# A change to a kernel

A Trainium2 kernel in Tile. Each change is traced through the code before it is run; then its result is given, and at the end why.

## The inputs

From the reference program:

~~~python
D_MODEL = 1024
BATCH = 1
SEQ = 256
DEPTH = 2
N_MIXERS = 2
N_POOL_LAYERS = (DEPTH + 1) // 2
N_DN_LAYERS = DEPTH // 2
RMS_EPS = 1e-6
POOL_WINDOWS = (2, 4, 8, 16)
POOL_GROUPS = len(POOL_WINDOWS)
POOL_GROUP_DIM = D_MODEL // POOL_GROUPS
DN_HEAD_DIM = 128
DN_HEADS = D_MODEL // DN_HEAD_DIM
DN_KEY_DIM = DN_HEADS * DN_HEAD_DIM
DN_CONV = 4
DN_CHUNK = 64
DN_IN_DIM = 4 * DN_KEY_DIM + 2 * DN_HEADS
DENSE_FF = 2816
N_EXPERTS = 8
TOP_K = 2
EXPERT_FF = 3584
DEPTH_2 = 1
MEM_LEN = 256
HD = 64
SB_HEADS = 8
FOX_HEADS = 8
MEM_HEADS = 4
MEM_HD = 128
D_SB = SB_HEADS * HD
D_FOX = FOX_HEADS * HD
D_MEM = MEM_HEADS * MEM_HD
N_BRANCH = 3
D_FF = 4 * D_MODEL
BLOCK_Q = 128
EPS = 1e-6
NEG_INF = -1e30
SPLITS = (D_SB, D_SB, D_SB, D_FOX, D_FOX, D_FOX, FOX_HEADS, D_MEM, N_BRANCH * D_MODEL)
D_IN = sum(SPLITS)
_drawn_inputs = setup_inputs
def setup_inputs(seed=0):
    out = dict(first_inputs(seed))
    for name, value in second_inputs(seed + 1).items():
        if name != "x":
            out[name + "_2"] = value
    return out
def setup_inputs(seed=0):
    import zlib
    import numpy as np
    out = dict(_drawn_inputs(seed))
    spreads = {}
    factors = {'g_mix_norm_2': 5.423,
     'g_mem_norm_2': 8.0,
     'g_fox_q_2': 8.0,
     'g_fox_k_2': 8.0,
     'g_mem_q_2': 8.0,
     'g_mem_k_2': 8.0,
     'g_mlp_norm_2': 9.36}
    for name, (base, spread) in spreads.items():
        noise = np.random.default_rng([zlib.crc32(name.encode()), seed]).standard_normal(out[name].shape)
        drawn = base * np.exp(spread * noise) if base else spread * noise
        out[name] = __import__('jax').numpy.asarray(drawn.astype(out[name].dtype))
    for name, factor in factors.items():
        out[name] = (out[name] * factor).astype(out[name].dtype)
    return out
~~~

## The kernel

This version passes the check below. Parts that the changes do not touch are left out, as marked.

~~~python
import math
from contextlib import ExitStack, contextmanager, nullcontext
import numpy as np
import concourse.bass as bass
import concourse.tile as tile
from concourse import mybir
from concourse._compat import with_exitstack
F32 = mybir.dt.float32
F32R = mybir.dt.float32r
BF16 = mybir.dt.bfloat16
I32 = mybir.dt.int32
AF = mybir.ActivationFunctionType
OP = mybir.AluOpType
AX = mybir.AxisListType
PSUM = bass.MemoryType.PSUM
# ... lines 16 to 84 left out
        u += [tblk(w, OFF_SBQ + b * 128), tblk(w, OFF_SBK + b * 128)]
    u += nat(OFF_SBV)
    for c0 in (OFF_FQ, OFF_FK, OFF_FV, OFF_MQ):
        u += nat(c0)
    u += branch(0, "w_branch_sb_2")
    u += branch(1, "w_branch_fox_2")
    u += branch(2, "w_branch_mem_2")
    u += [nrow("w_out_2", k, 0, D) for k in range(KD)]
    u += ffn_units(16, lambda i: [tblk("w_ff_up_2", (2 * i + r) * 128) for r in range(2)],
                   "w_ff_down_2")
    return u
def unit_cols(u):
    kind = u[1]
    if kind == "t":
        return u[3] * u[4]
    if kind == "n":
        return u[4] * u[5]
    if kind == "g":
        return 512
    return u[5]
def pack_tiles(units, cap, first=()):
    tiles, cur, n = [], [], 0
    for u in units:
        c = unit_cols(u)
        if n + c > (first[len(tiles)] if len(tiles) < len(first) else cap):
            tiles.append((cur, n))
            cur, n = [], 0
        cur.append(u)
        n += c
    tiles.append((cur, n))
    return tiles
def lay_unit(inp, u):
    w = inp[u[0]][0]
    kind = u[1]
    if kind == "t":
        _, _, c0, k, n = u
        return w[:k * 128, c0:c0 + n].reshape(k, 128, n).transpose(1, 0, 2).reshape(128, k * n)
    if kind == "n":
        _, _, r0, c0, n, k = u
        return w[r0 * 128:(r0 + k) * 128, c0:c0 + n].reshape(k, 128, n).transpose(1, 0, 2).reshape(128, k * n)
    if kind == "g":
        return w[u[2]].reshape(2, 128, 256).transpose(1, 0, 2).reshape(128, 512)
    _, _, e, r, c0, n = u
    return w[e, r * 128:(r + 1) * 128, c0:c0 + n]
def lay_stream(inp, units, cap, first=()):
    tiles = pack_tiles(units, cap, first)
    out = np.empty(128 * sum(n for _, n in tiles), np.float32)
    o = 0
    for us, n in tiles:
        blk = out[o:o + 128 * n].reshape(128, n)
        c = 0
        for u in us:
            m = unit_cols(u)
            blk[:, c:c + m] = lay_unit(inp, u)
            c += m
        o += 128 * n
    return out
def const_cols():
    p = np.arange(128)[:, None]
    f = np.arange(128)[None, :]
    parts = {}
    parts["ident"] = (p == f)
    parts["tri"] = (p <= f)
    parts["tris"] = (p < f)
    parts["low"] = (p >= f)
    parts["ones"] = np.ones((128, 128))
    parts["ones2"] = (p // 64 == f // 64)
    parts["negi"] = np.where(p <= f, 0.0, NEG)
    parts["negs"] = np.where(p < f, 0.0, NEG)
    parts["negc"] = np.where(p >= f, 0.0, NEG)
    parts["iota"] = f + 0 * p
    for s in (1, 2, 4, 8, 16, 32, 64):
        parts["lv%d" % s] = ((p // s) == (f // s) + 1) & ((p // (2 * s)) == (f // (2 * s)))
    parts["m1t"] = ((f // 1) == (p // 1) + 1) & ((p // 2) == (f // 2))
    parts["lt8"] = np.broadcast_to((np.arange(8)[None, :] < np.arange(8)[:, None]).reshape(1, 64), (128, 64))
    icnt = np.zeros((128, 8))
    for g, w in enumerate((2, 4, 8, 16)):
        for t in range(2):
            icnt[:, t * 4 + g] = 1.0 / np.minimum(np.arange(t * 128, t * 128 + 128) + 1, w)
    parts["icnt"] = icnt
# ... lines 165 to 172 stand in the diff
    out = np.zeros((128, 4, 2, 256), np.float32)
    for g, w in enumerate((2, 4, 8, 16)):
        cnt = np.minimum(t + 1, w)
        for sc in range(2):
            d = t - (s + sc * 128)
            out[:, g, sc] = ((d >= 0) & (d < w)) * 1.0 - (d == 0) * cnt
    return out.reshape(128, 2048)
def small_cols(inp):
    parts = {}
    parts["conv"] = inp["dn_conv_w"][0].reshape(4, 24, 128).transpose(2, 1, 0).reshape(128, 96)
    parts["ng"] = inp["dn_norm_g"][0].reshape(128, 1)
    fq = inp["g_fox_q_2"][0]
    fk = inp["g_fox_k_2"][0]
    parts["fqg"] = np.concatenate([fq, fq]).reshape(128, 1)
    parts["fkg"] = np.concatenate([fk, fk]).reshape(128, 1)
    parts["mqg"] = inp["g_mem_q_2"][0].reshape(128, 1)
    parts["mkg"] = inp["g_mem_k_2"][0].reshape(128, 1)
    parts["rw"] = inp["moe_router_w"][0].reshape(KD, 128, NE).transpose(1, 0, 2).reshape(128, KD * NE)
    for n, a in (("dtb", "dn_dt_bias"), ("alog", "dn_a_log"), ("rb", "moe_router_b"), ("bf", "b_forget_2")):
        parts[n] = np.broadcast_to(inp[a][0].reshape(1, 8), (128, 8))
    return parts
SMALL_COLS = [("conv", 96), ("ng", 1), ("fqg", 1), ("fkg", 1), ("mqg", 1), ("mkg", 1),
              ("dtb", 8), ("alog", 8), ("rb", 8), ("bf", 8), ("rw", 64)]
def lay_inputs(inputs):
    inp = {k: np.asarray(v) for k, v in inputs.items()}
    rows = np.stack([inp["norm_mix_g"][0], inp["norm_ffn_g"][0], inp["norm_mix_g"][1], inp["norm_ffn_g"][1],
                     inp["final_norm_g"], inp["pool_scale"][0], inp["g_mem_norm_2"][0],
                     inp["g_mix_norm_2"][0], inp["g_mlp_norm_2"][0]])
    sm = small_cols(inp)
    return {
        "x": np.ascontiguousarray(inp["x"][0]),
        "mem": np.ascontiguousarray(inp["mem_2"][0]),
        "rows": np.ascontiguousarray(rows),
        "g0": np.ascontiguousarray(inp["norm_mix_g"][0].reshape(KD, 128).T),
        "small": np.ascontiguousarray(np.concatenate([sm[n] for n, _ in SMALL_COLS], axis=1)),
        "cst": np.concatenate([v for v in const_cols().values()], axis=1),
        "band": band_const(),
        "slots": slot_const(),
        "w_first": lay_stream(inp, plan_first(), RAW_D),
        "w_moe": lay_stream(inp, plan_moe(), RAW_M),
        "w_second": lay_stream(inp, plan_second(), RAW_D),
    }
CH = [(r, c) for r in range(2) for c in range(2)]
def cs(c):
    return slice(c * 128, (c + 1) * 128)
class Stream:
    def __init__(self, kb, units, src, cap, first=()):
        self.kb, self.src, self.cap = kb, src, cap
        self.raw = None
        self.tiles = pack_tiles(units, cap, first)
        self.units = units
        self.where = []
        for i, (us, n) in enumerate(self.tiles):
            c = 0
            for u in us:
                self.where.append((i, c))
                c += unit_cols(u)
        self.offs = [0]
        for _, n in self.tiles:
            self.offs.append(self.offs[-1] + n)
        self.loaded = {}
        self.next_load = 0
        self.i = 0
    def pool(self, i):
        return self.raw[i % len(self.raw)] if isinstance(self.raw, list) else self.raw
    def load(self, pieces=1):
        i = self.next_load
        if i >= len(self.tiles):
            return
        n = self.tiles[i][1]
        r = self.pool(i).tile([128, self.cap], F32, name="raw")
        step = n // pieces
        for c in range(0, n, step):
            ap = bass.AP(tensor=self.src.tensor, offset=self.src.offset + self.offs[i] * 128 + c,
                         ap=[[n, 128], [1, step]])
            self.kb.nc.sync.dma_start(r[:, c:c + step], ap)
        self.loaded[i] = r
        self.next_load += 1
    def plain(self, expect=None):
        u = self.units[self.i]
        assert expect is None or u[0] == expect, (u, expect)
        t, c = self.where[self.i]
        self.i += 1
        while self.next_load <= t:
            self.load()
        return self.loaded[t][:, c:c + unit_cols(u)]
    def nxt(self, expect=None, gain=None):
        nc = self.kb.nc
        n = unit_cols(self.units[self.i])
        raw = self.plain(expect)
        hi = self.kb.wsp.tile([128, 1024], F32R, name="whi")
        lo = self.kb.wsp.tile([128, 1024], F32R, name="wlo")
        with self.kb.held():
            if gain is None:
                nc.scalar.copy(hi[:, :n], raw)
                nc.vector.tensor_tensor(lo[:, :n], raw, hi[:, :n].bitcast(F32), op=OP.subtract)
            else:
                nc.scalar.activation(hi[:, :n], raw, AF.Copy, scale=gain)
                nc.vector.scalar_tensor_tensor(lo[:, :n], raw, gain, hi[:, :n].bitcast(F32),
                                               op0=OP.mult, op1=OP.subtract)
        return hi, lo
class Slab:
    def __init__(self, pool):
        self.t = pool.tile([128, RAW_M], F32, name="raw")
        self.end, self.tags = 0, {}
    def tile(self, shape, dtype, name, tag=None, bufs=1):
        n = int(np.prod(shape[1:]))
        spots = self.tags.setdefault(tag or name, [])
        if len(spots) < bufs:
            spots.append(self.end)
            self.end += n
            assert self.end <= RAW_M
        else:
            spots.append(spots.pop(0))
        a = self.t[:, spots[-1]:spots[-1] + n]
        if dtype != F32:
            a = a.bitcast(dtype)
        if len(shape) == 3:
            a = a.rearrange("p (a b) -> p a b", a=shape[1])
        return a
class KB:
    def __init__(self, ctx, tc, I, out):
        self.ctx, self.tc, self.I, self.out = ctx, tc, I, out
        self.nc = tc.nc
        self.r, self.sts, self.sqs = {}, {}, {}
        self.pins = [None, None, 0]
    def pool(self, name, bufs=1, **kw):
        return self.tc.tile_pool(name=name, bufs=bufs, reuse_waits="tile", **kw)
    def setup(self, wsp):
        nc, I = self.nc, self.I
        enter, pool = self.ctx.enter_context, self.pool
        self.cp = enter(pool("consts"))
        self.hp = enter(pool("hres"))
        self.gp = enter(pool("gp"))
        self.sp = enter(pool("small", 2))
        self.rxs = ExitStack()
        self.rx = self.rxs.enter_context(pool("rx", 4, side="right"))
        self.wsps = ExitStack()
        self.wsp = self.wsps.enter_context(pool("wsp", wsp, side="right"))
        self.h = self.hp.tile([128, 2, D], F32, name="h")
        x = I["x"].rearrange("(c p) d -> p c d", p=128)
        for c in range(2):
            nc.sync.dma_start(self.h[:, c], x[:, c])
        self.g0 = self.cp.tile([128, KD], F32, name="g0")
        nc.sync.dma_start(self.g0, I["g0"])
        cc = const_cols()
        n = sum(v.shape[1] for v in cc.values())
        ct = self.cp.tile([128, n], F32, name="cst")
        nc.sync.dma_start(ct[:, :128], I["cst"][:, :128])
        self.C = {}
        o = 0
        for k, v in cc.items():
            self.C[k] = ct[:, o:o + v.shape[1]]
            o += v.shape[1]
        m = sum(w for _, w in SMALL_COLS)
        st = self.cp.tile([128, m], F32, name="smallc")
        o = 0
# ... lines 330 to 337 stand in the diff
        def rest():
            nc.sync.dma_start(ct[:, 128:], I["cst"][:, 128:])
            nc.sync.dma_start(st, I["small"])
            nc.sync.dma_start(slots, I["slots"])
        self.rest = rest
    def start(self):
        self.st.load(self.st.tiles[0][1] // 1024)
    def row(self, i):
        g = self.gp.tile([128, D], F32, name="grow", bufs=2)
        r = self.I["rows"]
        self.nc.sync.dma_start(g, bass.AP(tensor=r.tensor, offset=r.offset + i * D, ap=[[0, 128], [1, D]]))
        return g
    def mm3(self, out, l, r, first, last):
        mm = self.nc.tensor.matmul
        mm(out, l[0], r[0], start=first, stop=False)
        mm(out, l[0], r[1], start=False, stop=False)
        mm(out, l[1], r[0], start=False, stop=last)
    def split_ps(self, hi, lo, ps):
        self.last_hi = self.nc.scalar.copy(hi, ps)
        self.last_lo = self.nc.vector.tensor_tensor(lo, ps, hi.bitcast(F32), op=OP.subtract)
    def hold(self, act, dve, units):
        self.pins = [act, dve, units]
    def first(self, ins, others):
        for o in others:
            self.tc.add_manual_dep(o.ins, ins.ins.name,
                                   mybir.DependencyInfo(mybir.DependencyClass.NoSync, mybir.DependencyReason.DATA),
                                   reason="order of the chain")
    def soon(self, n):
        return self.tc.high_priority(offset=n) if n else nullcontext()
    @contextmanager
    def held(self):
        if self.pins[2] <= 0:
            yield
            return
        self.pins[2] -= 1
        with self.tc.issue_after(self.pins[0].ins), self.tc.issue_after(self.pins[1].ins):
            yield
    @contextmanager
    def behind(self, last=None):
        hi, lo = last or (self.last_hi, self.last_lo)
        with self.tc.issue_after(hi.ins), self.tc.issue_after(lo.ins):
            yield
    def guess(self, y, x):
        self.nc.vector.tensor_scalar(y.bitcast(I32), x.bitcast(I32), -0.5, float(0x5F3759DF), op0=OP.mult, op1=OP.add)
    def rsqrt(self, x, pool, cols, name="rq"):
        V = self.nc.vector
        t = pool.tile([128, cols], F32, name=name + "t")
        y = pool.tile([128, cols], F32, name=name)
        self.guess(y, x)
        for _ in range(3):
            V.tensor_tensor(t, y, y, op=OP.mult)
            V.scalar_tensor_tensor(t, t, -0.5, x, op0=OP.mult, op1=OP.mult)
            V.scalar_tensor_tensor(y, t, 1.5, y, op0=OP.add, op1=OP.mult)
        return y
    def rsqrt1(self, x, name):
        V, pool = self.nc.vector, self.sp
        m = pool.tile([128, 1], F32, name=name + "m")
        t = pool.tile([128, 1], F32, name=name + "t")
        y = pool.tile([128, 1], F32, name=name)
        self.guess(y, x)
        V.tensor_scalar(m, x, -0.5, None, op0=OP.mult)
        for _ in range(3):
            V.scalar_tensor_tensor(t, y, m, y, op0=OP.mult, op1=OP.mult)
            V.scalar_tensor_tensor(y, t, 1.5, y, op0=OP.add, op1=OP.mult)
        return y
    def sumsq(self, x, c, name="ss"):
        s = self.sp.tile([128, 2], F32, name=name)
        for i in range(2):
            self.sqs[c, i] = self.square(x[:, c, i * 512:(i + 1) * 512], s[:, i:i + 1])
        return s
    def square(self, x, out, pool=None):
        j = pool.tile([128, 512], F32, name="junk2", bufs=2) if pool else self.gp.tile([128, 512], F32, name="junk")
        self.last_sq = self.nc.scalar.activation(j, x, AF.Square, scale=1.0 / 32, accum_out=out)
        return self.last_sq
    def hsum(self, x, c, r=None):
        s = self.sumsq(x, c)
        t = self.sp.tile([128, 1], F32, name="st")
        self.sts[c] = self.nc.vector.scalar_tensor_tensor(t, s[:, 0:1], EPS, s[:, 1:2], op0=OP.add, op1=OP.add)
        (self.r if r is None else r)[c] = self.rsqrt1(t, "r%d" % c)
    def norm_t(self, h, g, pool, ps, dst=None, name="xn", tname="xT", tag="pt", r=None, tpool=None, prio=1000,
# ... lines 418 to 424 left out
        for c in range(2):
            with self.soon(prio):
                for q in range(2):
                    sl = slice(q * 512, (q + 1) * 512)
# ... lines 429 to 454 left out
    def small_n(self, st, xT, name, n, pool, ps, tag="pt"):
# ... lines 456 to 458 left out
        for k in range(KD):
            ks = slice(k * n, (k + 1) * n)
            self.mm3(p[:n], (w[0][:, ks], w[1][:, ks]), (xT[0][:, k], xT[1][:, k]), k == 0, k == KD - 1)
        t = pool.tile([n, NT], F32, name="sm%d" % n)
        nc.scalar.copy(t, p[:n])
# ... lines 464 to 484 left out
    def pool_layer(self, st):
        nc, tc, I = self.nc, self.tc, self.I
        with self.pool("pl", 1) as pl, self.pool("plps", 4, space=PSUM) as ps, \
# ... lines 488 to 504 left out
            nc.scalar.copy(bandr, band)
# ... lines 506 to 508 left out
            for c in range(2):
                for n in range(2):
                    s = slice(n * 512, (n + 1) * 512)
                    nc.scalar.activation(uh[:, c, s], acc[c][n], AF.Copy, scale=self.r[c])
# ... lines 513 to 516 left out
            for b in range(0, KD, 2):
                p = ps.tile([128, 2, NT], F32, name="pt")
                for r in range(2):
                    ch = slice((b + r) * 128, (b + r + 1) * 128)
# ... lines 521 to 545 left out
    def ffn(self, st, row, pairs, up, down, gate=None, last=False, at=-1, extra=None):
        nc, tc = self.nc, self.tc
        with self.pool("ff", 1) as pl, self.pool("ffps", 4, space=PSUM) as ps, \
# ... lines 549 to 588 left out
            for c in range(2):
                for n in range(2):
                    sl = slice(n * 512, (n + 1) * 512)
# ... lines 592 to 603 left out
    def dn_decay(self, st, xT, pl, pm):
        nc, C = self.nc, self.C
        mm = nc.tensor.matmul
# ... lines 607 to 613 left out
        nc.scalar.activation(e, e, AF.Exp, scale=-1.0)
# ... lines 615 to 624 left out
        nc.scalar.copy(gc, p)
# ... lines 626 to 635 left out
    def dn_core(self, st, xT, dec, pl, wk, pa, pm):
        nc, C = self.nc, self.C
        mm = nc.tensor.matmul
# ... lines 639 to 645 left out
        def conv(part, hp, y):
            ps = proj(part, hp)
            for r in range(2):
                blk = part * 8 + 2 * hp + r
                cw = C["conv"][:, blk * 4:blk * 4 + 4]
                nc.scalar.activation(y[:, r], ps[:, r], AF.Copy, scale=cw[:, 3:4])
# ... lines 652 to 656 left out
        def normed(part, hp, y):
# ... lines 658 to 672 left out
            nc.scalar.copy(y, p)
            if part == 1:
                kd = self.rooms[2].tile([128, 2, 128], F32, name="kdec", bufs=4)
                for r in range(2):
                    h = 2 * hp + r
                    nc.scalar.activation(kd[:, r], n[:, 2 * r], AF.Copy, scale=ekd[:, 0, h:h + 1])
# ... lines 679 to 730 left out
    def softplus(self, out, x, pool, shape):
# ... lines 732 to 736 left out
        nc.scalar.activation(e, e, AF.Exp, scale=-1.0)
# ... lines 738 to 745 left out
    def dn_solve(self, hp, qT, kT, wk, pm, beta, dt):
        nc, C = self.nc, self.C
        mm, V = nc.tensor.matmul, nc.vector
# ... lines 749 to 769 left out
        for s, Q in self.lev.items():
# ... lines 771 to 777 left out
            nc.scalar.copy(packed(T), even(p))
# ... lines 779 to 786 left out
            r = slice(0, Q.shape[2])
# ... lines 788 to 791 left out
    def dn_out(self, hp, prep, vT, wk, pm, beta, egc):
        nc, C = self.nc, self.C
        mm, V = nc.tensor.matmul, nc.vector
# ... lines 795 to 802 left out
        nc.scalar.copy(v, p)
# ... lines 804 to 807 left out
        for r in range(2):
            h = 2 * hp + r
            nc.scalar.activation(vn[:, 2 * r], p[:, r], AF.Copy, scale=beta[:, 0, h:h + 1])
# ... lines 811 to 813 left out
        S = vs.tile([128, 2, 128], F32, name="state", bufs=2)
        nc.scalar.copy(S, p[:, :2])
# ... lines 816 to 820 left out
        qs = kq.tile([128, 4, 128], F32, name="qstate", tag="nmat", bufs=2)
        for r in range(2):
            h = 2 * hp + r
            nc.scalar.activation(qs[:, r], p[:, r], AF.Copy, scale=egc[:, 1, h:h + 1])
            nc.scalar.activation(qs[:, 2 + r], p[:, 2 + r], AF.Copy, scale=egc[:, 1, h:h + 1])
        V.tensor_tensor(qs[:, 0:2], v.rearrange("p (r c) d -> p r c d", c=2)[:, :, 1], qs[:, 0:2], op=OP.subtract)
        p = bank()
        for r in range(2):
            mm(p[:, r], W[:, 2 * r + 1], qs[:, r], start=True, stop=True)
        for r in range(2):
            h = 2 * hp + r
            nc.scalar.activation(vn[:, 2 * r + 1], p[:, r], AF.Copy, scale=beta[:, 1, h:h + 1])
# ... lines 833 to 836 left out
        for r in range(2):
            nc.scalar.copy(o[:, 2 * r], p[:, 2 * r])
            V.tensor_tensor(o[:, 2 * r + 1], p[:, 2 * r + 1], qs[:, 2 + r], op=OP.add)
# ... lines 840 to 847 left out
    def route(self, pl, rp, ps):
        nc, tc, C, V = self.nc, self.tc, self.C, self.nc.vector
        st = self.st
        mm = nc.tensor.matmul
# ... lines 852 to 860 left out
        for c in range(2):
            for q in range(2):
                sl = slice(q * 512, (q + 1) * 512)
# ... lines 864 to 869 left out
                copied = nc.scalar.copy(hT[:, 4 * q:4 * q + 4, cs(c)], p)
# ... lines 871 to 880 left out
            nc.scalar.activation(self.hn[:, c], hg[:, c], AF.Copy, scale=self.r[c])
# ... lines 882 to 891 left out
        V.tensor_reduce(rank, gt, axis=AX.X, op=OP.add)
# ... lines 893 to 908 left out
        V.tensor_reduce(m, lg, axis=AX.X, op=OP.max)
# ... lines 910 to 913 left out
    def gate(self):
        V = self.nc.vector
        lg, m = self.weigh
        V.tensor_tensor(lg, lg, self.sel, op=OP.mult)
        V.tensor_reduce(m, lg, axis=AX.X, op=OP.add)
        V.reciprocal(m, m)
        V.tensor_tensor(self.gates, lg, m[:, :, None].to_broadcast([128, 2, NE]), op=OP.mult)
    def mem_norm(self, ps):
        nc = self.nc
        rp = Slab(self.rx)
        mem = rp.tile([128, 2, D], F32, name="mem")
        m = self.I["mem"].rearrange("(c p) d -> p c d", p=128)
        r = {}
        for c in range(2):
            nc.sync.dma_start(mem[:, c], m[:, c])
            self.hsum(mem, c, r=r)
        _, self.mT = self.norm_t(mem, self.row(6), rp, ps, dst=mem, tname="mT", r=r, tpool=Slab(self.rx))
        self.rp = rp
    def memory(self, st, pa, pm):
        nc, C = self.nc, self.C
        acc = [pm.tile([128, 512], F32, name="pn", bufs=2) for _ in range(2)]
        self.heads(self.nat512(st, self.mT, "w_mem_kv_2", acc), 4, C["mkg"], self.mk, self.rp, pa)
        acc = [pm.tile([128, 512], F32, name="pm%d" % i) for i in range(2)]
        for c, p in enumerate(self.nat512(st, self.mT, "w_mem_kv_2", acc)):
            nc.scalar.copy(self.mv[:, c], p)
    def slots(self, oh, es):
        n = es.stop - es.start
        for c in range(2):
            ins = self.nc.vector.tensor_tensor(oh[:, c, :n], self.C["iota"][:, None, :96].to_broadcast([128, n, 96]),
                                               self.pos[:, c, es][:, :, None].to_broadcast([128, n, 96]),
                                               op=OP.is_equal)
        return ins
    def gather(self, pl, rp, ps):
        nc, V = self.nc, self.nc.vector
        self.xg = pl.tile([128, KD, NE, 96], F32, name="xg")
        oh = rp.tile([128, 2, 1, 96], F32, name="oh")
        ins = self.slots(oh, slice(0, 1))
        with self.tc.issue_after(ins.ins):
            self.gate()
        for q in range(2):
            p = ps.tile([128, 4, 96], F32, name="pt")
            for k in range(4):
                ks = slice((4 * q + k) * 128, (4 * q + k + 1) * 128)
                for c in range(2):
                    nc.tensor.matmul(p[:, k], self.hn[:, c, ks], oh[:, c, 0], start=c == 0, stop=c == 1)
            if q:
                V.tensor_copy(self.xg[:, 4:8, 0], p)
            else:
                nc.scalar.copy(self.xg[:, 0:4, 0], p)
        cnt = pl.tile([128, 1], F32, name="cntf")
        cnti = pl.tile([128, 1], I32, name="cnti")
        self.counts = pl.tile([128, NE], I32, name="counts")
        V.tensor_copy(self.counts, self.pos[:, 2])
        V.tensor_reduce(cnt, self.pos[:, 2], axis=AX.X, op=OP.max)
        V.tensor_copy(cnti, cnt)
        self.most = cnti
    def gather_rest(self, wk, pt, groups):
        nc, V = self.nc, self.nc.vector
        for es in groups:
            n = es.stop - es.start
            oh = wk.tile([128, 2, 3, 96], F32, name="oh", bufs=1)
            self.slots(oh, es)
            for k in range(KD):
                p = pt.tile([128, n, 96], F32, name="pt")
                for c in range(2):
                    nc.tensor.matmul(p, self.hn[:, c, k * 128:(k + 1) * 128], oh[:, c, :n],
                                     start=c == 0, stop=c == 1)
                if k % 2:
                    V.tensor_copy(self.xg[:, k, es], p)
                else:
                    nc.scalar.copy(self.xg[:, k, es], p)
                yield
    def spread(self, e, wk, pt):
        nc, C, V = self.nc, self.C, self.nc.vector
        og = wk.tile([128, 2, 256], F32, name="og", bufs=1)
        for c in range(2):
            V.tensor_scalar(og[:, c], C["iotas"], self.pos[:, c, e:e + 1], self.gates[:, c, e:e + 1],
                            op0=OP.is_equal, op1=OP.mult)
        p = pt.tile([128, 2, 2, 128], F32, name="pt")
        for r in range(2):
            for t in range(2):
# ... lines 995 to 1003 stand in the diff
                self.pool("mody", 1, space=PSUM) as pd:
            with self.pool("mow", 2) as wk, self.tc.manual_schedule(engines={mybir.EngineType.PE}):
                self.expert_loop(wk, pg, pt, pd)
            raws.close()
            self.rxs.close()
    def expert_loop(self, wk, pg, pt, pd):
        nc, C, V = self.nc, self.C, self.nc.vector
        mm = nc.tensor.matmul
        st = self.stm
        self.pins[2] = 0
        spreads = {}
        gx = pg.tile([128, 2, 256], F32, name="gx")
        self.dx = pd.tile([128, 512], F32, name="dx")
        dx, tx = self.dx[:, :256], gx[:, 0].rearrange("p (j f) -> p j f", j=2)
        for t in (gx, self.dx):
            V.memset(t, 0.0)
        chunks = [(e, c) for e in range(NE) for c in range(len(FFC))]
        acc = {}
        count = {}
        prev = None
        def main(p, xg, ws, w, ks=range(KD)):
            for k in ks:
                for s in range(2):
                    mm(p[s * 64:(s + 1) * 64, :w], xg[:, k, 0:64], ws[k][:, s * w:(s + 1) * w],
                       start=k == 0, stop=k == KD - 1)
        def extra(r, xg, ws, w, ks=range(KD)):
            for k in ks:
                for q in range(4):
                    mm(gx[q * 32:(q + 1) * 32, r, :w], xg[:, k, 64:96], ws[k][:, q * w:(q + 1) * w],
                       start=k == 0, stop=k == KD - 1, skip_group_check=True)
        def both(r, p, xg, ws, w):
            if e or c == 3:
                main(p, xg, ws, w // 2)
                step()
                return
            n = RAW_M // w
            for k in range(0, KD, n):
                ks = range(k, min(KD, k + n))
                main(p, xg, ws, w // 2, ks)
                with self.tc.If(count[e] > 64):
                    extra(r, xg, ws, w // 4, ks)
                step()
        def extra_down(hTx, ws, c):
            n = len(ws) // 4
            for f, w in enumerate(ws):
                g, j = divmod(f, n)
                for q in range(4):
                    mm(dx[q * 32:(q + 1) * 32], hTx[:, j, g * 32:(g + 1) * 32], w[:, q * 256:(q + 1) * 256],
                       start=c == 0 and f == 0, stop=c == len(FFC) - 1 and f == len(ws) - 1, skip_group_check=True)
        def tokens(e):
            count[e] = nc.values_load(self.counts[0:1, e:e + 1], engines=(mybir.EngineType.PE,), min_val=0, max_val=NT)
        def step():
            next(rest.get(e, iter(())), None)
        def scatter(e):
            first, more = spreads.pop(e)
            y, yx = ys.pop(e)
            for t in range(2):
                ps = [pt.tile([128, 512], F32, name="pt") for _ in range(2)]
# ... lines 1062 to 1070 stand in the diff
        ys = {}
        tokens(0)
        rest = {i: self.gather_rest(wk, pt, g) for i, g in enumerate(((slice(1, 2), slice(2, 3)), (slice(3, 5),),
                                                                      (slice(5, 8),)))}
        for i in range(len(chunks) + 1):
            cur = None
            if i < len(chunks):
                e, c = chunks[i]
                w = FFC[c]
                xg = self.xg[:, :, e]
                wg = [st.plain("moe_w_gate") for _ in range(KD)]
                p = pg.tile([128, 512], F32, name="pg")
                both(0, p, xg, wg, w)
                hid = wk.tile([128, 512], F32, name="hid")
                nc.scalar.activation(hid[:, :w // 2], p[:, :w // 2], AF.Silu)
                if ys:
                    scatter(e0)
                if c == 2:
                    spreads[e] = self.spread(e, wk, pt)
                wu = [st.plain("moe_w_up") for _ in range(KD)]
                p = pg.tile([128, 512], F32, name="pu")
                both(1, p, xg, wu, w)
                V.tensor_tensor(hid[:, :w // 2], p[:, :w // 2], hid[:, :w // 2], op=OP.mult)
                if e or c == 3:
                    with self.tc.If(count[e] > 64):
                        extra(0, xg, wg, w // 4)
                        extra(1, xg, wu, w // 4)
                if (e, c) == (1, 1):
                    self.rare(pg, pt, pd)
                hidx = wk.tile([128, 256], F32, name="hidx")
                nc.scalar.activation(hidx[:, :w // 4], gx[:, 0, :w // 4], AF.Silu)
                V.tensor_tensor(hidx[:, :w // 4], gx[:, 1, :w // 4], hidx[:, :w // 4], op=OP.mult)
            if prev:
                e0, c0, hT, hTx = prev
                if c0 == 0:
                    acc[e0] = pd.tile([128, 512], F32, name="dacc")
                wd = [st.plain("moe_w_down") for _ in range(FFC[c0] // 128)]
                for f, wf in enumerate(wd):
                    s, j = divmod(f, len(wd) // 2)
                    for n in range(2):
                        mm(acc[e0][n * 64:(n + 1) * 64], hT[:, j, s * 64:(s + 1) * 64], wf[:, n * 512:(n + 1) * 512],
                           start=c0 == 0 and f == 0, stop=c0 == len(FFC) - 1 and f == len(wd) - 1)
                if i < len(chunks):
                    step()
                if c == 2 and e + 1 < NE:
                    tokens(e + 1)
            if i < len(chunks):
                p = pt.tile([128, 4, 128], F32, name="pt")
                for j in range(w // 256):
                    nc.tensor.transpose(p[:, j], hid[:, j * 128:(j + 1) * 128], C["ident"])
                cur_hT = wk.tile([128, 4, 128], F32, name="hT")
                nc.scalar.copy(cur_hT[:, :w // 256], p[:, :w // 256])
                with self.tc.If(count[e] > 64):
                    for j in range(w // 512):
                        nc.tensor.transpose(tx[:, j], hidx[:, j * 128:(j + 1) * 128], C["ident"])
                    if c:
                        extra_down(hTx, wd, c0)
                cur_hTx = wk.tile([128, 2, 128], F32, name="hTx")
                V.tensor_copy(cur_hTx[:, :w // 512], tx[:, :w // 512])
                cur = (e, c, cur_hT, cur_hTx)
            if prev and c0 == len(FFC) - 1:
                with self.tc.If(count[e0] > 64):
                    extra_down(hTx, wd, c0)
                y = wk.tile([128, 512], F32, name="y", bufs=1)
                nc.scalar.copy(y, acc.pop(e0))
                yx = wk.tile([128, 256], F32, name="yx", bufs=1)
                V.tensor_copy(yx, dx)
                ys[e0] = y, yx
            prev = cur
        scatter(NE - 1)
    def block2(self, st):
        nc, V = self.nc, self.nc.vector
        with self.pool("b2", 1) as pl, ExitStack() as first:
            px = first.enter_context(self.pool("b2x", 1))
            with self.pool("b2ps", 3, space=PSUM) as pa, self.pool("b2pm", 1, space=PSUM) as pm:
                xT, finish = self.entry(px, pl, pa)
                lf, nF = self.forget(st, xT, pl, pm)
                q, k, v = self.qkv(pl)
                for b in range(4):
                    p = self.pair_t(st, xT, "w_in_2", pa)
                    nc.scalar.activation(q[:, b], p[:, 0], AF.Copy, scale=0.125)
                    nc.scalar.copy(k[:, b], p[:, 1])
# ... lines 1153 to 1161 left out
    def nat(self, st, xT, pa, t):
        acc = [pa.tile([128, 512], F32, name="pt") for _ in range(2)]
        for c, p in enumerate(self.nat512(st, xT, "w_in_2", acc)):
            self.nc.scalar.copy(t[:, c], p)
        return [t[:, c] for c in range(2)]
    def entry(self, px, pl, ps):
# ... lines 1168 to 1173 left out
        def scale(eng, c, q):
# ... lines 1175 to 1177 left out
        for c in range(2):
            scale(nc.gpsimd, c, 0)
            with self.tc.issue_after(sq.ins) if c else nullcontext():
                square(0, c, 0)
            ins = scale(V, c, 1)
# ... lines 1183 to 1209 left out
    def nat512(self, st, xT, name, acc):
        for k in range(0, KD, 2):
            w = st.nxt(name)
            for c in range(2):
                cs = slice(c * 128, (c + 1) * 128)
# ... lines 1215 to 1219 left out
    def heads(self, ps2, n, gain, out, wk, ps, tag="pt", bufs=None):
        nc, V = self.nc, self.nc.vector
        w = 512 // n
        for c in range(2):
# ... lines 1224 to 1226 left out
            V.tensor_reduce(s, sq.rearrange("p (h d) -> p h d", h=n), axis=AX.X, op=OP.add)
# ... lines 1228 to 1234 left out
            nc.scalar.activation(out[:, :, cs(c)], p, AF.Copy, scale=gain)
    def forget(self, st, xT, pl, pm):
        nc, C, V = self.nc, self.C, self.nc.vector
        mm = nc.tensor.matmul
# ... lines 1239 to 1249 left out
        nc.scalar.copy(nF, p)
        return lf, nF
    def mix(self, st, xT, first, lf, nF, pl, wk, pa, pm):
        nc, C, V = self.nc, self.C, self.nc.vector
# ... lines 1254 to 1304 left out
    def stick(self, hb, q, k, v, o, wk, pm):
        nc, C, V = self.nc, self.C, self.nc.vector
        mm = nc.tensor.matmul
        po = pm.tile([128, NT], F32, name="po")
        for r in range(2):
            ps = slice(r * 64, (r + 1) * 64)
# ... lines 1311 to 1314 left out
            nc.scalar.copy(z, pz)
            e = wk.tile([128, 384], F32, name="sbe", tag="e2")
            nc.scalar.activation(e, z, AF.Abs)
            nc.scalar.activation(e, e, AF.Exp, scale=-1.0)
# ... lines 1319 to 1335 left out
    def fox(self, hb, q, k, v, lf, nF, o, wk, pm):
        nc, C, V = self.nc, self.C, self.nc.vector
        mm = nc.tensor.matmul
        po = pm.tile([128, NT], F32, name="po")
        for r in range(2):
            h = 2 * hb + r
            ps = slice(r * 64, (r + 1) * 64)
# ... lines 1343 to 1351 left out
            nc.scalar.copy(fr[:, 128:256], pf[:, 0:128])
# ... lines 1353 to 1361 left out
            for c, s in enumerate((slice(0, 128), slice(128, 384))):
                V.tensor_reduce(m[:, c:c + 1], z[:, s], axis=AX.X, op=OP.max, negate=True)
                nc.scalar.activation(z[:, s], z[:, s], AF.Exp, bias=m[:, c:c + 1], accum_out=l[:, c:c + 1])
            V.reciprocal(l, l)
            for c, s in enumerate((slice(0, 128), slice(128, 384))):
# ... lines 1367 to 1370 left out
            nc.scalar.copy(pt, pT)
# ... lines 1372 to 1374 left out
    def mematt(self, hh, mq, mk, mv, o, wk, pm):
        nc, C, V = self.nc, self.C, self.nc.vector
        mm = nc.tensor.matmul
# ... lines 1378 to 1383 left out
        V.tensor_reduce(m, pz, axis=AX.X, op=OP.max)
        V.tensor_scalar(m, m, -sc, None, op0=OP.mult)
        z = wk.tile([128, 2, NT], F32, name="mmz", tag="z2")
        for c in range(2):
            nc.scalar.activation(z[:, c], pz[:, c], AF.Exp, bias=m[:, c:c + 1], scale=sc, accum_out=l[:, c:c + 1])
# ... lines 1389 to 1396 left out
        nc.scalar.copy(pt, pT)
# ... lines 1398 to 1412 left out
    def overflow(self, first, room, pg, pt, pd):
        nc, C, V = self.nc, self.C, self.nc.vector
        mm = nc.tensor.matmul
# ... lines 1416 to 1431 left out
        for e in range(NE):
# ... lines 1433 to 1435 left out
            for q in range(2):
# ... lines 1437 to 1441 left out
                nc.scalar.copy(xg[:, q * 512:(q + 1) * 512], p)
# ... lines 1443 to 1447 left out
            nc.scalar.copy(oht, p[:, :257])
            acc = [pd.tile([128, 512], F32, name="dacc"), self.dx]
            f0 = 0
            for fw in FFC:
# ... lines 1452 to 1465 left out
                for s in halves:
# ... lines 1467 to 1470 left out
                    nc.scalar.copy(hT[:, s * 512:(s + 1) * 512], p)
# ... lines 1472 to 1477 left out
            for s in range(2):
                ys = y[:, s * 512:(s + 1) * 512]
                nc.scalar.activation(ys, acc[s], AF.Copy, scale=oht[:, 256:257])
# ... lines 1481 to 1486 left out
def build(ctx, tc, I, out):
# ... lines 1488 to 1494 left out
    with kb.pool("mkv") as mkp:
# ... lines 1496 to 1502 left out
        more = raws.enter_context(kb.pool("rawm", 4, side="right"))
        kb.stm.raw = [kb.rx] * 4 + [more] * 4
# ... lines 1505 to 1532 left out
~~~

## The check

Each version is built for the chip and then run in the instruction-level simulator with its race detector on. The run must end, and the outputs must be finite and agree with the reference within bounds. A version can fail by a data race, a semaphore race, a deadlock, NaN or inf, wrong values, a read of memory that it has not written, or a refusal by the build. The simulator fills memory that was never written with NaN and refuses most reads of bytes that still belong to an earlier tile. Tile gives a tile its slot at its first write; tiles of one tag take their slots in the order in which the code first writes them, while other ready work may be reordered; a deadlock over slots is found when the kernel is built.

## Change 1, to the kernel above

~~~diff
--- before.py
+++ after.py
@@ -165,8 +165,8 @@
     return {k: np.ascontiguousarray(v, dtype=np.float32) for k, v in parts.items()}
 def slot_const():
     f = np.broadcast_to(np.arange(128), (128, 128))
-    quad = np.arange(128)[:, None] // 32 == np.arange(4)
-    return np.concatenate([f % 64, 64 + f % 32, quad], axis=1).astype(np.float32)
+    odd = np.arange(128)[:, None] // 32 % 2 == np.arange(2)
+    return np.concatenate([f % 64, 64 + f % 32, odd], axis=1).astype(np.float32)
 def band_const():
     s = np.arange(128)[:, None]
     t = np.arange(256)[None, :]
@@ -330,8 +330,8 @@
         for k, w in SMALL_COLS:
             self.C[k] = st[:, o:o + w]
             o += w
-        slots = self.cp.tile([128, 260], F32, name="slots")
-        self.C["iotas"], self.C["quad"] = slots[:, :256], slots[:, 256:]
+        slots = self.cp.tile([128, 258], F32, name="slots")
+        self.C["iotas"], self.C["odd"] = slots[:, :256], slots[:, 256:]
         self.st = Stream(self, plan_first(), I["w_first"], RAW_D)
         self.stm = Stream(self, plan_moe(), I["w_moe"], RAW_M)
         self.st2 = Stream(self, plan_second(), I["w_second"], RAW_D)
@@ -995,9 +995,9 @@
                 nc.tensor.transpose(p[:, r, t], og[:, t, r * 128:(r + 1) * 128], C["ident"])
         first = wk.tile([128, 2, 128], F32, name="og1", bufs=1)
         nc.scalar.copy(first, p[:, 0])
-        more = wk.tile([128, 4, 2, 128], F32, name="og2", bufs=1)
-        for n in range(4):
-            nc.scalar.activation(more[:, n], p[:, 1], AF.Copy, scale=C["quad"][:, n:n + 1])
+        more = wk.tile([128, 2, 2, 128], F32, name="og2", bufs=1)
+        for n in range(2):
+            nc.scalar.activation(more[:, n], p[:, 1], AF.Copy, scale=C["odd"][:, n:n + 1])
         return first, more
     def experts(self, raws):
         with self.pool("mogu", 1, space=PSUM) as pg, self.pool("most", 3, space=PSUM) as pt, \
@@ -1062,9 +1062,11 @@
                 for n in range(2):
                     mm(ps[n], first[n * 64:(n + 1) * 64, t], y[n * 64:(n + 1) * 64], start=True, stop=True)
                 with self.tc.If(count[e] > 64):
-                    for n in range(4):
-                        mm(ps[n // 2][:, (n % 2) * 256:(n % 2 + 1) * 256], more[:, n, t], yx,
-                           start=False, stop=True, skip_group_check=True)
+                    for n in range(2):
+                        for s in range(2):
+                            rows = slice(s * 64, (s + 1) * 64)
+                            mm(ps[s][:, n * 256:(n + 1) * 256], more[rows, n, t], yx[rows],
+                               start=False, stop=True, skip_group_check=True)
                 for n in range(2):
                     hs = self.h[:, t, n * 512:(n + 1) * 512]
                     self.late = [V.tensor_tensor(hs, ps[n], hs, op=OP.add)]
~~~

### Trace

1. The hunks, in order.
- `slot_const`: the four `quad` columns become two `odd` columns, `p // 32 % 2 == np.arange(2)`. The DRAM input `slots` goes from 260 to 258 columns.
- `setup`: the SBUF tile `slots` in pool `consts` becomes [128, 258], and `C["odd"] = slots[:, 256:]` replaces `C["quad"]`.
- `spread`: `more` (tag `og2`, `bufs=1`) shrinks from [128, 4, 2, 128] to [128, 2, 2, 128], and two ScalarE copies out of `p[:, 1]` replace four.
- `scatter`: inside `tc.If(count[e] > 64)`, four matmuls over 128 partitions become four over 64 partitions, `rows` = 0:64 or 64:128. They write `ps[s][:, n*256:(n+1)*256]` in the two tiles of tag `pt`.

2. Constant and tile. The concatenation has 128 + 128 + 2 = 258 columns, equal to the tile. `nc.sync.dma_start(slots, I["slots"])` in `rest` writes all of it, `C["odd"]` included. Column 0 is 1 on partitions 0:32 and 64:96, column 1 on 32:64 and 96:128. No printed line still names `C["quad"]`; `overflow` is partly left out and cannot be checked for it. Shapes agree.

3. `spread`. `og[:, c]` compares `iotas` with `pos`, so columns 128:256 match slot 64 + f % 32, four copies of 32 slots. After the transpose, `p[:, 1, t]` holds on partition p the gate of slot 64 + p % 32 against 128 tokens. The copy `more[:, n]` has shape [128, 2, 128], like `p[:, 1]`, and the scale is a [128, 1] fp32 SBUF pointer, legal for ScalarE. n = 0 and 1 write the whole tile. The two removed copies only read `p` and the `quad` scale, from the `slots` tile that the kept copies read too, and wrote parts of `more` that no longer exist, so no wait for another buffer goes with them. SBUF use falls by 2 KiB per partition.

4. Is the arithmetic kept? `extra_down` writes `dx[q*32:(q+1)*32]` from `w[:, q*256:(q+1)*256]`, so quadrant q of `yx` holds output columns q·256 to (q+1)·256 for slots 64 to 95.
- n=0, s=0: rows 0:64, the mask keeps 0:32, quadrant 0, into `ps[0][:, 0:256]`, columns 0:256 of `h`.
- n=0, s=1: rows 64:128, the mask keeps 64:96, quadrant 2, into `ps[1][:, 0:256]`, columns 512:768.
- n=1, s=0: the mask keeps 32:64, quadrant 1, into `ps[0][:, 256:512]`, columns 256:512.
- n=1, s=1: the mask keeps 96:128, quadrant 3, into `ps[1][:, 256:512]`, columns 768:1024.
In each trip the quadrant is 2s + n and the destination starts at s·512 + n·256 = (2s + n)·256. The sums match the quadrant layout of `dx`.

5. Are the operands legal? `more[rows, n, t]` is [64, 128] and `yx[rows]` is [64, 256]. Both start at partition 0 or both at 64. The output covers 128 partitions from partition 0 and 256 fp32 columns, half of one 2 KiB bank. The Trainium skill, "TensorE: Matmul & The Clock Gate", states that the row position of the tile must equal the start partition of both SBUF operands, at 0, 32, 64 or 96, and the column position the start partition of the output. Starts 0 and 64 with column 0 meet this.

6. Are the bytes written before the read? `V.tensor_copy(yx, dx)` writes all 128 partitions of `yx`. `dx` is set to 0.0 by `V.memset(t, 0.0)` over `self.dx` before the loop, and `extra_down` covers all four quadrants when the count is over 64. The masked rows multiply the same `yx` values as before, now 64 rows in place of 128, so no new NaN source enters. `more` is written at `c == 2` of expert e and read in `scatter(e)` after it; the next `spread` comes at `c == 2` of expert e+1, later in code order than that scatter.

7. Accumulation bits. `mm(ps[n], first[n*64:(n+1)*64, t], y[n*64:(n+1)*64], start=True, stop=True)` writes all 512 columns on 128 partitions of `ps[n]`. The Trainium skill, "PSUM — Partial Sum Buffer", states that such a first matmul clears the bits of its bank and sets them on the columns it writes, and that a later matmul without the flag adds where the bit is set. `ps[0]` and `ps[1]` are two live tiles of 2 KiB per partition, one bank each, so the second start does not clear the first bank. All four new matmuls add onto set bits.

8. Is there a bank conflict between row tiles? The same PSUM page warns that two TensorE writes from different row tiles of one tiling mode into one bank and quadrant at the same time collide, raising an error or giving wrong sums, and that software must keep them apart. Tile gives two TensorE instructions queue order only, which does not cover that case. The writes per token block t, by bank and row tile:
- `ps[0]`: start matmul from rows 0:64; new (n=0, s=0) from rows 0:64; new (n=1, s=0) from rows 0:64.
- `ps[1]`: start matmul from rows 64:128; new (n=0, s=1) from rows 64:128; new (n=1, s=1) from rows 64:128.
The index `s` picks both the bank and the rows, in `ps[s]` and `slice(s * 64, (s + 1) * 64)`. Each bank is thus written by one row tile only. Neighbours on TensorE, such as (0,0) and (0,1), come from different row tiles and may overlap, yet they write different banks. Within one bank and one row tile, matmuls start and complete in program order, and the two new ones also have disjoint columns.

9. Across t and across calls. For t = 1 two more `pt` tiles come from a pool of 3 slots. With tiles taken in turn, t=0 holds slots A and B, and t=1 takes C for `ps[0]` and A for `ps[1]`. Slot A then passes from rows 0:64 to rows 64:128. Is that a cross-tile write into one bank? The new tile gets its slot at its first write, after the release of the old one, and the release depends on `V.tensor_tensor(hs, ps[n], hs, op=OP.add)`, which itself waits for the last matmul into that bank. The VectorE read stands between the two row tiles. The number of tiles of tag `pt` and their order of first writes are unchanged, so no more slots are needed than before.

10. The reader. The add reads `ps[n]` after the `If` block, whose matmul count stays four. The last writer of `ps[0]` is now the third matmul and of `ps[1]` the fourth; Tile tracks both by the tile. When no count exceeds 64 the block is skipped and only the constant and `spread` changes run.

11. Weighing. No fault follows from the printed lines: shapes, mask, column mapping and written-bits all close. The riskiest new access is the 64-row accumulation into `ps[s]` with no semaphore among TensorE instructions. It is closed by `ps[s]` sharing its index with `rows`, the same pairing as the start matmul `first[n*64:(n+1)*64, t]` into `ps[n]`. The remaining doubt is a use of `C["quad"]` in lines left out. The version is expected to pass.

Verdict before the run: it passes the check (chance of passing: 88 in 100).

### Result

The version passed the check.

## Why change 1 passed

A near version failed with a data race:

~~~text
PsumBankConflict: PSUM bank conflict (core 0): PE WRITE(pt_14416) and the earlier PE WRITE(pt_14416) both use PSUM bank 4, partitions 0-31, and nothing orders them: the earlier instruction is PE instruction #4416 and engine PE is only synchronized with PE instructions through #4397. PSUM collision: two Tensor Engine matmuls from different row tiles (stationary operands at SBUF partitions 0 and 32, tiling mode 32x128) write the same PSUM bank quadrant (partitions 0-127 and 0-127) without ordering. The PE array runs different row tiles of one tiling mode concurrently; on trn2 this is NRT error 1004 (PSUM_COLLISION) at 4 or more fp32 columns per matmul and silently wrong sums at 1-2 columns.
[cut]
~~~

From that version to this one:

~~~diff
--- before.py
+++ after.py
@@ -166,5 +166,6 @@
 def slot_const():
     f = np.broadcast_to(np.arange(128), (128, 128))
-    return np.concatenate([f % 64, 64 + f % 32], axis=1).astype(np.float32)
+    odd = np.arange(128)[:, None] // 32 % 2 == np.arange(2)
+    return np.concatenate([f % 64, 64 + f % 32, odd], axis=1).astype(np.float32)
 def band_const():
     s = np.arange(128)[:, None]
@@ -330,6 +331,6 @@
             self.C[k] = st[:, o:o + w]
             o += w
-        slots = self.cp.tile([128, 256], F32, name="slots")
-        self.C["iotas"] = slots
+        slots = self.cp.tile([128, 258], F32, name="slots")
+        self.C["iotas"], self.C["odd"] = slots[:, :256], slots[:, 256:]
         self.st = Stream(self, plan_first(), I["w_first"], RAW_D)
         self.stm = Stream(self, plan_moe(), I["w_moe"], RAW_M)
@@ -995,6 +996,7 @@
         first = wk.tile([128, 2, 128], F32, name="og1", bufs=1)
         nc.scalar.copy(first, p[:, 0])
-        more = wk.tile([128, 2, 128], F32, name="og2", bufs=1)
-        nc.scalar.copy(more, p[:, 1])
+        more = wk.tile([128, 2, 2, 128], F32, name="og2", bufs=1)
+        for n in range(2):
+            nc.scalar.activation(more[:, n], p[:, 1], AF.Copy, scale=C["odd"][:, n:n + 1])
         return first, more
     def experts(self, raws):
@@ -1061,8 +1063,9 @@
                     mm(ps[n], first[n * 64:(n + 1) * 64, t], y[n * 64:(n + 1) * 64], start=True, stop=True)
                 with self.tc.If(count[e] > 64):
-                    for n in range(4):
-                        qs = slice(n * 32, (n + 1) * 32)
-                        mm(ps[n // 2][:, (n % 2) * 256:(n % 2 + 1) * 256], more[qs, t], yx[qs],
-                           start=False, stop=True, skip_group_check=True)
+                    for n in range(2):
+                        for s in range(2):
+                            rows = slice(s * 64, (s + 1) * 64)
+                            mm(ps[s][:, n * 256:(n + 1) * 256], more[rows, n, t], yx[rows],
+                               start=False, stop=True, skip_group_check=True)
                 for n in range(2):
                     hs = self.h[:, t, n * 512:(n + 1) * 512]
~~~

The place most likely to break is the `If(count[e] > 64)` block of `scatter`, where four matmuls accumulate into two PSUM banks with only queue order among them. The rule comes from the Trainium skill, "PSUM — Partial Sum Buffer": different row tiles must not write one bank at the same time. The message agrees with it.

The near version took `more[qs, t]` and `yx[qs]` with `qs = slice(n * 32, (n + 1) * 32)` into `ps[n // 2]`. Trips n = 0 and n = 1 start at partitions 0 and 32 and both write `ps[0]`. That fits "stationary operands at SBUF partitions 0 and 32, tiling mode 32x128" on one tile, `pt_14416`, so they are the pair: the printed part of the message names no source line, but no other printed matmul takes an operand that starts at partition 32, and the version without these slices passed. Their disjoint columns did not help.

Here `ps[s]` and `rows = slice(s * 64, (s + 1) * 64)` share the index `s`. Bank `ps[0]` sees rows 0:64 only and `ps[1]` rows 64:128 only, as in the start matmul from `first[n * 64:(n + 1) * 64, t]`. The `odd` mask zeroes the unwanted 32 of the 64 rows, so quadrant 2s + n lands at column (2s + n)·256. Before the change all four matmuls spanned 128 rows behind the `quad` mask. A chip run: not run.

The trace in hindsight. The forecast was right. Step 8 decided it: it listed the writers of each bank by row tile and found that `s` selects both `ps[s]` and `rows`. Step 4 closed the column mapping, and its four trips recount correctly.

Step 9 rested on a guess, "With tiles taken in turn", for which of the 3 `pt` slots each tile takes; its closing argument, the release after the VectorE add, does not depend on that order. Step 2 left open a use of `C["quad"]` in the left-out lines of `overflow`; the successful build settles that none is traced.

To carry over. When a change slices the matmul operands to fewer partitions, list for each PSUM tile the start partitions of all matmuls that write it. Writes from different row tiles of one tiling mode into one PSUM bank quadrant collide even at disjoint columns unless something beyond TensorE queue order separates them.
